# A change to a kernel

A Trainium2 kernel in Tile. Each change is traced through the code before it is run; then its result is given, and at the end why.

## The inputs

From the reference program:

~~~python
D_MODEL = 1024
BATCH = 1
SEQ = 2048
DEPTH = 1
GRID_W = 64
CTX_LEN = 256
D_MIX = D_MODEL
RET_DIM = 64
RET_WIDTH = D_MIX // 2
RET_HEADS = RET_WIDTH // RET_DIM
RWKV_DIM = 64
RWKV_WIDTH = D_MIX - RET_WIDTH
RWKV_HEADS = RWKV_WIDTH // RWKV_DIM
DECAY_LORA = 64
ICLR_LORA = 64
GATE_LORA = 128
CHUNK = 128
CONV_W = 3
N_EXPERTS = 16
EC_CAPACITY = 2
D_EXPERT = D_MODEL
ROPE_BASE = 10000.0
NORM_EPS = 1e-6
RWKV_GN_EPS = 64e-5
RET_COLS = 5 * RET_WIDTH
RWKV_SPLITS = (RWKV_WIDTH, RWKV_WIDTH, RWKV_WIDTH, DECAY_LORA, DECAY_LORA, ICLR_LORA, GATE_LORA, GATE_LORA)
RWKV_COLS = sum(RWKV_SPLITS)
D_IN = RET_COLS + RWKV_COLS
kernel_name = 'hybrid_retention_rwkv7_ecmoe_dit_layer'
_drawn_inputs = setup_inputs
def setup_inputs(seed: int = 0) -> dict:
    key = jax.random.key(seed)
    ks = jax.random.split(key, 24)
    nrm = lambda k, shape, s: s * jax.random.normal(k, shape, jnp.float32)
    L, D, W, E, F = DEPTH, D_MODEL, RWKV_WIDTH, N_EXPERTS, D_EXPERT
    return {
        'x': nrm(ks[0], (BATCH, SEQ, D), 1.0),
        'c': nrm(ks[1], (BATCH, D), 1.0),
        'ctx': nrm(ks[2], (BATCH, CTX_LEN, D), 1.0),
        'c_ctx': nrm(ks[3], (D,), 1.0),
        'w_mod': nrm(ks[4], (L, D, 6 * D), 0.5 * D ** -0.5),
        'b_mod': nrm(ks[5], (L, 6 * D), 0.02),
        'norm_gains': 1.0 + nrm(ks[6], (L, 4, D), 0.1),
        'w_in': nrm(ks[7], (L, D, D_IN), D ** -0.5),
        'rwkv_conv': jnp.array([0.3, 1.0, 0.3], jnp.float32)[None, :, None] + nrm(ks[8], (L, CONV_W, RWKV_COLS), 0.05),
        'rwkv_w0': jnp.linspace(-6.0, -1.0, W, dtype=jnp.float32) + nrm(ks[9], (L, 2, W), 0.1),
        'rwkv_w2': nrm(ks[10], (L, 2, DECAY_LORA, W), 0.5 * DECAY_LORA ** -0.5),
        'rwkv_a0': nrm(ks[11], (L, W), 0.1),
        'rwkv_a2': nrm(ks[12], (L, ICLR_LORA, W), 0.5 * ICLR_LORA ** -0.5),
        'rwkv_g2': nrm(ks[13], (L, 2, GATE_LORA, W), GATE_LORA ** -0.5),
        'rwkv_k_k': 0.85 + nrm(ks[14], (L, W), 0.05),
        'rwkv_k_a': 1.0 + nrm(ks[15], (L, W), 0.05),
        'rwkv_r_k': nrm(ks[16], (L, W), 0.1),
        'rwkv_lnx_w': 1.0 + nrm(ks[17], (L, W), 0.1),
        'rwkv_lnx_b': nrm(ks[18], (L, W), 0.02),
        'w_out': nrm(ks[19], (L, D_MIX, D), D_MIX ** -0.5),
        'w_router': nrm(ks[20], (L, D, E), D ** -0.5),
        'w_gate': nrm(ks[21], (L, E, D, F), D ** -0.5),
        'w_up': nrm(ks[22], (L, E, D, F), D ** -0.5),
        'w_down': nrm(ks[23], (L, E, F, D), F ** -0.5),
    }
def setup_inputs(seed=0):
    import zlib
    import numpy as np
    out = dict(_drawn_inputs(seed))
    spreads = {}
    factors = {'rwkv_lnx_b': 6.423}
    for name, (base, spread) in spreads.items():
        noise = np.random.default_rng([zlib.crc32(name.encode()), seed]).standard_normal(out[name].shape)
        drawn = base * np.exp(spread * noise) if base else spread * noise
        out[name] = __import__('jax').numpy.asarray(drawn.astype(out[name].dtype))
    for name, factor in factors.items():
        out[name] = (out[name] * factor).astype(out[name].dtype)
    return out
~~~

## The kernel

This version passes the check below. Parts that the changes do not touch are left out, as marked.

~~~python
from contextlib import ExitStack
import numpy as np
import concourse.bass as bass
import concourse.tile as tile
from concourse import mybir
from concourse._compat import with_exitstack
F32 = mybir.dt.float32
F32R = mybir.dt.float32r
BF16 = mybir.dt.bfloat16
I32 = mybir.dt.int32
AF = mybir.ActivationFunctionType
OP = mybir.AluOpType
AX = mybir.AxisListType
PSUM = bass.MemoryType.PSUM
D = 1024
T = 2048
TC = 256
HD = 64
W = 512
KT = 8
# ... lines 21 to 27 left out
def constants():
# ... lines 29 to 45 left out
    off = np.concatenate([(j // 16) < (t // 16), (j // 16) > (t // 16)], 1).astype(f)
# ... lines 47 to 65 left out
class K:
    pass
@with_exitstack
def body(ctx: ExitStack, tc, a, out, scratch, stop=None, only=None):
    nc = tc.nc
    g = K()
    consts = ctx.enter_context(tc.tile_pool(name="consts", bufs=1))
    ident = consts.tile([128, 128], F32, name="ident")
# ... lines 74 to 95 left out
        return bass.AP(tensor=ap.tensor, offset=ap.offset, ap=[[0, 128], [1, n]])
# ... lines 97 to 99 left out
    def columns_phase():
        with ExitStack() as es:
# ... lines 102 to 104 left out
            u.wp = es.enter_context(tc.tile_pool(name="uw", bufs=2))
# ... lines 106 to 109 left out
            u.pps = pps = es.enter_context(tc.tile_pool(name="up", bufs=1, space=PSUM))
# ... lines 111 to 123 left out
            for j in range(2):
                wm.append(pool.tile([128, KT, 256], F32, name="wm", bufs=2))
                nc.sync.dma_start(out=wm[j], in_=wv[:, :, 256 * j:256 * j + 256])
            raw = pool.tile([128, 128], F32, name="praw")
# ... lines 128 to 142 left out
            def normed(src, n, rows):
                xt = one.tile([128, D], F32, name="hx", bufs=3)
                for r0, ap in rows:
                    nc.sync.dma_start(out=xt[r0:r0 + ap.shape[0], :], in_=ap)
                junk = one.tile([128, D], BF16, name="hjunk")
                ss = one.tile([128, 1], F32, name="hss", bufs=4)
                nc.scalar.activation(junk[:n], xt[:n], AF.Square, accum_out=ss[:n])
                nc.scalar.activation(ss[:n], ss[:n], AF.Sqrt, scale=1.0 / D, bias=eps1[:n])
                nc.vector.reciprocal(ss[:n], ss[:n])
                nc.vector.tensor_scalar(xt[:n], xt[:n], ss[:n], None, op0=OP.mult)
                return xt
            def turned(tiles, n, k):
                pt = pps.tile([128, 512], F32, name="ht", bufs=2)
                for i, xt in enumerate(tiles):
                    nc.tensor.transpose(pt[:, i * n:(i + 1) * n], xt[:n, 128 * k:128 * k + 128], ident[:n, :n])
                return pt
# ... lines 159 to 177 left out
            def tiles_of(s, t0, m):
                src = ctx_d if s else x_d
                return [normed(src, 128, [(0, src[t0 + j:t0 + j + 128, :])]) for j in range(0, m, 128)]
            def new():
                return (big.tile([128, KT, WIDTH], F32R, name="hi"), big.tile([128, KT, WIDTH], F32R, name="lo"))
# ... lines 183 to 198 left out
            def prepare(segs):
                hi, lo = new()
                edges(segs, hi, lo)
                for s, t0, m, c in steps(segs):
                    xs = tiles_of(s, t0, m)
# ... lines 204 to 215 left out
            hi, lo = new()
            wait = pool.tile([128, KT, 768], F32, name="wait")
            spot = lambda s, t0: 0 if s else 256 + t0
            for s, t0, m, c in steps(PARTS[0]):
                xs = tiles_of(s, t0, m)
                for k in range(KT):
                    o = spot(s, t0)
                    nc.vector.tensor_copy(wait[:, k, o:o + m], turned(xs, 128, k)[:, :m])
            hx = normed(x_d, 4, [(0, x_d[511:513, :]), (2, x_d[1279:1281, :])])
            pt = pps.tile([128, 512], F32, name="pz", bufs=2)
            for j in range(8):
                if j >= 2:
                    wm.append(pool.tile([128, KT, 256], F32, name="wm", bufs=2))
# ... lines 229 to 251 left out
            for s, t0, m, c in steps(PARTS[0]):
                for k in range(KT):
                    o = spot(s, t0)
                    modulated(wait[:, k, o:o + m], k, s, hi[:, k, c:c + m], lo[:, k, c:c + m], m)
# ... lines 256 to 258 left out
            u.tp = es.enter_context(tc.tile_pool(name="ut", bufs=1))
# ... lines 260 to 263 left out
            for i, segs in enumerate(PARTS):
# ... lines 265 to 270 left out
                nxt = []
                u_cols(u, hi, lo, pieces, lambda: nxt.append(prepare(PARTS[i + 1])) if i + 1 < len(PARTS) else None)
                if nxt:
                    hi, lo = nxt[0]
                    mod_rows(u, range(8 * i, 8 * i + 8))
    MK = 2
    def mod_rows(u, pieces):
        for j in pieces:
            cols = slice(2048 + 256 * j, 2048 + 256 * j + 256)
            acc = u.tp.tile([128, 256], F32, name="macc")
# ... lines 281 to 297 left out
    def u_cols(u, hi, lo, pieces, between):
        wp, tp, pps, lnb = u.wp, u.tp, u.pps, u.lnb
# ... lines 300 to 303 left out
        def weights(*cols):
# ... lines 305 to 307 left out
            for k in range(0, KT, 2):
                raw = wp.tile([128, 2, 256], F32, name="wraw", bufs=2)
# ... lines 310 to 338 left out
        tp = sub.enter_context(tc.tile_pool(name="ul", bufs=1, reuse_waits="tile"))
# ... lines 340 to 346 left out
        for pi, (s, t0, n, _) in enumerate(pieces):
# ... lines 348 to 368 left out
        for pi, (s, t0, n, _) in enumerate(pieces):
# ... lines 370 to 383 left out
        tp = sub.enter_context(tc.tile_pool(name="uk", bufs=1, reuse_waits="tile"))
# ... lines 385 to 434 left out
        ps = pps.tile([128, 512], F32, name="pz", bufs=2)
# ... lines 436 to 458 left out
    def in_order(op):
        return lambda *args, **kw: tc.keep_in_program_order(op(*args, **kw))
    mm, turn = in_order(nc.tensor.matmul), in_order(nc.tensor.transpose)
    SLOTS = 14
    RAWS = 3
# ... lines 464 to 469 left out
    def rwkv():
        with ExitStack() as es:
            one = es.enter_context(tc.tile_pool(name="s1", bufs=1))
            pps = es.enter_context(tc.tile_pool(name="sp", bufs=1, space=PSUM))
# ... lines 474 to 481 left out
            Dn, Dt = (one.tile([128, 16, 64], F32, name=n) for n in ("D", "Dt"))
# ... lines 483 to 495 left out
            class Job:
# ... lines 497 to 500 left out
                def loads(self):
                    d, col = self.d, self.col
                    def load(src, x):
                        nc.sync.dma_start(out=x.rearrange("p (h t) -> p h t", h=4),
                                          in_=src[:, :, col:col + NB].rearrange("h p t -> p h t"))
                        return x
# ... lines 507 to 565 left out
                def corners(self, q):
                    d, xp = self.d, self.e[:, 0:512].rearrange("p (t j) -> p t j", j=32)
                    for b2 in range(2):
                        r0 = 64 * q + 32 * b2
                        src = self.ab[r0:r0 + 32, q].rearrange("p m h (y z t) -> p t y z (m h)", y=2, z=2)[:, :, b2]
# ... lines 571 to 623 left out
                def solve(self):
# ... lines 625 to 658 left out
                    for m in self.o2:
                        self.pt[m] = one.tile([128, 2, 4, C], F32, name="ptt", bufs=3)
                        for q in range(2):
                            ps = pps.tile([128, 4, 128], F32, name="pD", bufs=2)[:, :, 0:C]
                            for s in range(4):
                                for hh in range(2):
                                    mm(ps[H[hh], s, :], self.at[H[q], m, s, 64 * hh:64 * hh + 64],
                                       y[m][H[q], 2 * s + hh, :], start=True, stop=True)
                            act.copy(out=self.pt[m][:, q], in_=ps)
                        yield
                def chain(self):
# ... lines 670 to 672 left out
                    for m in self.o2:
                        for q in self.o2:
                            c = 2 * m + q
                            z = Z[d]
                            if z is not None:
                                for h in range(8):
                                    s, hh = h // 2, h % 2
                                    mm(pus[hh][H[q], s, :], self.pt[m][H[hh], q, s, :], z[H[hh], s, :],
# ... lines 681 to 684 left out
                            yield
                            if not (self.last and c == (0 if d else 3)):
                                for h in range(8):
                                    s, hh = h // 2, h % 2
                                    mm(pz[H[hh], s, :], self.bkt[m, q][:, s, 64 * hh:64 * hh + 64],
# ... lines 690 to 698 left out
                            yield
                            if not self.ctx:
                                for h in range(8):
                                    s, hh = h // 2, h % 2
                                    o = pys[hh][H[q], s, :]
                                    mm(o, self.r[H[hh], s, c, :], z[H[hh], s, :], start=True, stop=False)
                                    mm(o, self.rb[m, q][:, h, :], uv[:, q, m, hc(h)], start=False, stop=True)
                                if q == self.o2[1]:
                                    yo = one.tile([128, W], F32, name="yo", bufs=2)
                                    for hh in range(2):
                                        act.copy(out=by_hh(yo)[:, hh], in_=pys[hh])
                                    nc.sync.dma_start(out=self.store[128 * m:128 * m + 128, :], in_=yo)
                            yield
            jobs = []
            for i in range(9):
                for d in range(2):
# ... lines 715 to 720 left out
                    jobs.append(Job(d, col, g.v[t0:t0 + NB, :], y0, i == 0, i == 8))
            def ahead(job):
                r = {i: [] for i in range(20)}
                r[0].append(job.loads)
                r[AT_LOAD] += [job.loads_b, job.decays]
                r[AT_DEC].append(job.decays_b)
                for i, (m, q) in enumerate((m, q) for m in job.o2 for q in job.o2):
                    r[AT_PROD + i].append(lambda m=m, q=q: job.product(m, q))
                for q in range(2):
                    r[AT_DIAG + q].append(lambda q=q: job.corners(q))
                for i in range(3):
                    r[AT_INV + i].append(lambda i=i: job.inverses(5 * i, 5 * i + 5))
                for q in range(2):
                    r[AT_INV + 2 + q].append(lambda q=q: job.off_diagonal(q))
                for i, dst in enumerate((Dn, Dt)):
                    for q in range(2):
                        r.setdefault(AT_SPREAD + i, []).append(lambda dst=dst, q=q: job.spread(dst, q))
# ... lines 738 to 749 left out
            chain = iter(())
            for j, job in enumerate(jobs):
                nxt = ahead(jobs[j + 1]) if j + 1 < len(jobs) else {}
                job.values()
                solve = job.solve()
                for i in range(SLOTS):
                    next(chain, None)
# ... lines 757 to 759 left out
                    next(solve)
# ... lines 761 to 764 left out
                    for f in side.get(SLOTS + i, []) + nxt.get(i, []):
                        f()
                side = nxt
                chain = job.chain()
            for _ in chain:
                fill(F_END)
            for _ in columns:
                pass
    AT_LOAD, AT_DEC, AT_PROD, AT_DIAG, AT_INV, AT_SPREAD = 2, 4, 5, 9, 11, 14
    F_START, F_SLOT, F_CUT, F_END = 6, 7.8, 1, 8
    def ret_columns(es, stage):
        wp = es.enter_context(tc.tile_pool(name="rw", bufs=KT))
        pool = es.enter_context(tc.tile_pool(name="rp", bufs=2))
        pps = es.enter_context(tc.tile_pool(name="rps", bufs=1, space=PSUM))
# ... lines 779 to 792 left out
        def states(i, kx, k, v, S):
            ps = pps.tile([128, 2, 4, HD], F32, name="pr", bufs=1)
            for d in range(2):
                for h in range(8):
                    mm(ps[H[h % 2], d, h // 2, :], (kx, k)[d][:, hc(h)], v[:, hc(h)], start=True, stop=True)
            f = pool.tile([128, W], F32, name="ru")[:, 0:256]
            act.copy(out=f.rearrange("p (s e) -> p s e", e=HD), in_=ps[:, 0])
# ... lines 800 to 809 left out
        def raw_weights(j, k, raw):
            nc.sync.dma_start(out=raw, in_=wv[:, k, W * j:W * j + W])
            return raw
        def weights(raw):
            hi, lo = wp.tile([128, W], F32R, name="rwh"), wp.tile([128, W], F32R, name="rwl")
            act.copy(out=hi, in_=raw)
            vec.tensor_sub(lo, raw, hi.bitcast(F32))
            return hi, lo
# ... lines 818 to 828 left out
        nxt, raws = [], []
        for n, (j, kind, i) in enumerate(todo):
            if nxt:
                w, nxt = nxt, []
# ... lines 833 to 837 left out
            for k in range(KT):
                for z, (x, y) in enumerate(((0, 0), (0, 1), (1, 0))):
                    mm(ps, h[:, x, k, :], w[k][y], start=(k == 0 and z == 0), stop=(k == KT - 1 and z == 2))
                    if k < KT - 1 or z < 2:
                        yield
                if k == 0 and n + 1 < len(todo):
                    ahead = fetch(*todo[n + 1])
                if len(w) < KT:
                    w.append(weights(raws.pop(0)))
                if i == 0 and j < 4 and k:
                    nxt.append(weights(raws.pop(0)))
                lead = k if i == 0 else k - 8 if i == 1 else -9
                if j < 4 and 0 <= lead + RAWS < KT:
                    raws.append(raw_weights(j + 1, lead + RAWS, pool.tile([128, W], F32, name="rwr", bufs=RAWS)))
# ... lines 852 to 865 left out
            yield True
            if kind == "v":
                back = states(i, kx, kt, u, back)
                yield True
# ... lines 870 to 873 left out
    g.x1, g.h2 = scratch("s_x1", [T, D]), scratch("s_h2", [T, D])
    NT = T // 128
    late = ctx.enter_context(tc.tile_pool(name="late", bufs=1))
    logits = late.tile([128, NT, 16], F32, name="logits")
    def out_phase():
        with ExitStack() as es:
            one = es.enter_context(tc.tile_pool(name="o1", bufs=1))
            two = es.enter_context(tc.tile_pool(name="o2", bufs=2))
            pps = es.enter_context(tc.tile_pool(name="op", bufs=1, space=PSUM))
# ... lines 883 to 893 left out
            rows = {n: one.tile([128, D], F32, name="row_" + n) for n in ("gt", "sh2", "sc2")}
            lnw = one.tile([128, W], F32, name="lnw")
            wr = one.tile([128, KT, 16], F32, name="wr")
            wh = one.tile([128, KT, D], F32R, name="woh")
            wl = one.tile([128, KT, D], F32R, name="wol")
            def weights():
                nc.scalar.dma_start(out=wr, in_=a["w_router"].rearrange("l (k p) e -> p (l k) e", p=128))
                wo = a["w_out"].rearrange("l (k p) n -> p (l k) n", p=128)
                for k in range(KT):
                    raw = one.tile([128, D], F32, name=("xt", "h2", "hT")[k % 3])
                    nc.scalar.dma_start(out=raw, in_=wo[:, k, :])
                    nc.scalar.copy(out=wh[:, k, :], in_=raw)
                    nc.vector.tensor_sub(wl[:, k, :], raw, wh[:, k, :].bitcast(F32))
                for i, (name, src) in enumerate((("gt", g.mod[0:1, :]), ("sh2", g.mod[1:2, :]), ("sc2", g.mod[2:3, :]))):
                    nc.scalar.dma_start(out=rows[name], in_=bcast(src, D))
                gain = one.tile([128, D], F32, name="xt")
                nc.scalar.dma_start(out=gain, in_=bcast(gains[1:2, :], D))
                nc.gpsimd.tensor_mul(rows["gt"], rows["gt"], gain)
                gain = one.tile([128, D], F32, name="h2")
                nc.scalar.dma_start(out=gain, in_=bcast(gains[2:3, :], D))
                nc.vector.scalar_tensor_tensor(rows["sc2"], rows["sc2"], 1.0, gain, op0=OP.add, op1=OP.mult)
# ... lines 915 to 918 left out
            def head_norm(x, eps):
                sq = one.tile([128, 2, W], F32, name="sq")
                nc.scalar.activation(sq, x, AF.Square)
                ss = two.tile([128, 16], F32, name="ss")
                nc.vector.tensor_reduce(ss, h16(sq), axis=AX.X, op=OP.add)
                rstd(ss, 1.0 / HD, eps)
                nc.vector.tensor_mul(h16(x), h16(x), ss[:, :, None].to_broadcast([128, 16, HD]))
            def advance(S, i):
                f = two.tile([128, 4, HD], F32, name="kvf")
# ... lines 928 to 935 left out
            class Chunk:
                def __init__(self, i):
                    self.i, self.r = i, slice(128 * i, 128 * i + 128)
                def turns(self):
# ... lines 940 to 942 left out
                    for j, n in enumerate(("qT", "kT")):
                        ps = pps.tile([128, 4, 128], F32, name="pt", bufs=2)
                        for s in range(4):
                            turn(ps[:, s, :], u[:, W * j + 128 * s:W * j + 128 * s + 128], ident)
                        t = one.tile([128, 4, 128], F32, name=n)
                        nc.scalar.copy(out=t, in_=ps)
                        self.T.append(t)
                def scores(self):
                    qT, kT = self.T
                    self.qds = two.tile([128, 2, 4, 128], F32, name="qds")
# ... lines 953 to 955 left out
                    for hh in range(2):
                        ps = pps.tile([128, 4, 128], F32, name="pt", bufs=2)
                        for s in range(4):
                            mm(ps[:, s, :], kT[H[hh], s, :], qT[H[hh], s, :], start=True, stop=True)
                        self.sm.append(one.tile([128, 2, 4, 128], F32, name="sm", bufs=4))
                        nc.vector.tensor_mul(self.sm[hh], ps[:, None].to_broadcast([128, 2, 4, 128]), rm[:, :, hh])
                def loads(self):
                    r = self.r
                    u = two.tile([128, 3 * W], F32, name="vg")
                    nc.sync.dma_start(out=u, in_=g.ret[r, 2 * W:])
                    Sb = two.tile([128, 4, HD], F32, name="Sb")
                    nc.sync.dma_start(out=Sb.rearrange("p s e -> p (s e)"), in_=g.rb[self.i])
                    ys = two.tile([128, 2, W], F32, name="ys")
# ... lines 969 to 976 left out
                def outputs(self, d, Sf):
                    u, Sb, yr = *self.parts[:2], self.yr
                    S = Sb if d else Sf
                    py = pps.tile([128, 2, 512], F32, name="py", bufs=1)
                    pyv = py[:, :, 0:256].rearrange("p z (s d) -> p z s d", d=HD)
                    for s in range(4):
                        for hh in range(2):
                            for th in range(2):
                                o = pyv[H[th], hh, s, :]
                                ts = slice(64 * th, 64 * th + 64)
                                mm(o, self.qds[H[hh], d, s, ts], S[H[hh], s, :], start=True, stop=False)
                                mm(o, self.sm[hh][:, d, s, ts], u[:, hc(2 * s + hh)], start=False, stop=True)
                    nc.scalar.copy(out=yr[:, d, :].rearrange("p (s z d) -> p z s d", z=2, d=HD), in_=pyv)
                def gated(self):
                    u, Sb, ys, bon, gs = self.parts
                    yr = self.yr
                    self.lat = lat = one.tile([128, D], F32, name="lat")
# ... lines 994 to 1001 left out
                def split(self):
                    self.lh = lh = one.tile([128, KT, 128], F32R, name="lh")
                    self.ll = ll = one.tile([128, KT, 128], F32R, name="ll")
                    for j in range(2):
                        ps = pps.tile([128, 4, 128], F32, name="pb", bufs=2)
                        for s in range(4):
                            turn(ps[:, s, :], self.lat[:, 512 * j + 128 * s:512 * j + 128 * s + 128], ident)
                        js = slice(4 * j, 4 * j + 4)
                        nc.scalar.copy(out=lh[:, js], in_=ps)
                        nc.vector.tensor_sub(ll[:, js], ps, lh[:, js].bitcast(F32))
                def mix(self, j):
                    if j == 0:
                        self.pm = pps.tile([128, 2, 512], F32, name="pm", bufs=1)
                    for k in range(KT):
                        for z, (x, w) in enumerate(((self.lh, wh), (self.lh, wl), (self.ll, wh))):
                            mm(self.pm[:, j, :], x[:, k, :], w[:, k, 512 * j:512 * j + 512],
                               start=(k == 0 and z == 0), stop=(k == KT - 1 and z == 2))
                def norms(self):
                    xt = one.tile([128, D], F32, name="xt")
                    nc.sync.dma_start(out=xt, in_=x_d[self.r, :])
                    pmf = self.pm.rearrange("p j n -> p (j n)")
                    junk = one.tile([128, D], BF16, name="junk")
                    self.t = t = one.tile([128, D], F32, name="h2")
                    ss = two.tile([128, 1], F32, name="s1_")
                    nc.scalar.activation(junk, pmf, AF.Square, accum_out=ss)
                    rstd(ss, 1.0 / D, eps1)
                    nc.vector.scalar_tensor_tensor(t, pmf, ss, rows["gt"], op0=OP.mult, op1=OP.mult)
                    nc.vector.tensor_add(xt, xt, t)
                    nc.scalar.dma_start(out=g.x1[self.r, :], in_=xt)
                    ss = two.tile([128, 1], F32, name="s2_")
                    nc.scalar.activation(junk, xt, AF.Square, accum_out=ss)
                    rstd(ss, 1.0 / D, eps1)
                    nc.vector.scalar_tensor_tensor(t, xt, ss, rows["sc2"], op0=OP.mult, op1=OP.mult)
                    nc.gpsimd.tensor_add(t, t, rows["sh2"])
                    nc.scalar.dma_start(out=g.h2[self.r, :], in_=t)
                def route(self):
                    hT = one.tile([128, KT, 128], F32, name="hT")
                    for j in range(2):
                        ps = pps.tile([128, 4, 128], F32, name="pb", bufs=2)
                        for s in range(4):
                            turn(ps[:, s, :], self.t[:, 512 * j + 128 * s:512 * j + 128 * s + 128], ident)
                        nc.scalar.copy(out=hT[:, 4 * j:4 * j + 4], in_=ps)
                    pl = pps.tile([128, 16], F32, name="pb", bufs=2)
                    for k in range(KT):
                        mm(pl, hT[:, k, :], wr[:, k, :], start=(k == 0), stop=(k == KT - 1))
                    nc.vector.tensor_copy(logits[:, self.i, :], pl)
            ch = [Chunk(i) for i in range(NT)]
            on = lambda i: 0 <= i < NT
            for i in range(-2, NT + 1):
# ... lines 1051 to 1075 left out
                    weights()
    if only != "m":
        out_phase()
    else:
        d_ = scratch("s_logits", [128, NT * 16])
        nc.sync.dma_start(out=logits.rearrange("p t e -> p (t e)"), in_=d_)
    if stop == "o":
        d_ = scratch("s_logits", [128, NT * 16])
        nc.sync.dma_start(out=d_, in_=logits.rearrange("p t e -> p (t e)"))
        return
# ... lines 1086 to 1092 stand in the diff
            aux = keep.tile([128, E_, NT, 5], BF16, name="aux")
            pos = keep.tile([128, 2, 128], F32, name="pos")
            slots = keep.tile([128, CAP], BF16, name="slots")
            take = weights(es)
            first = [take(nc.gpsimd) for _ in range(5)]
            with tc.tile_pool(name="tk", bufs=1) as one, tc.tile_pool(name="tkp", bufs=1, space=PSUM) as pps:
                z = one.tile([128, D], F32, name="zero")
                nc.gpsimd.memset(z, 0.0)
                top = one.tile([128, 257], F32, name="top")
                nc.sync.dma_start(out=top, in_=a["c_top"])
                same, before, part = top[:, 0:128], top[:, 128:256], top[:, 256:257]
                ex = one.tile([128, NT, E_], F32, name="ex")
                red = one.tile([128, NT], F32, name="red")
                b16 = lambda x: x[:, :, None].to_broadcast([128, NT, E_])
                nc.vector.tensor_reduce(red, logits, axis=AX.X, op=OP.max)
                nc.vector.tensor_sub(ex, logits, b16(red))
                nc.scalar.activation(ex, ex, AF.Exp)
                nc.vector.tensor_reduce(red, ex, axis=AX.X, op=OP.add)
                nc.vector.reciprocal(red, red)
                nc.vector.tensor_mul(ex, ex, b16(red))
                row = one.tile([16, T], F32, name="row")
                for j in range(4):
                    ps = pps.tile([16, 4, 128], F32, name="pr", bufs=2)
                    for i in range(4):
                        nc.tensor.transpose(ps[:, i, :], ex[:, 4 * j + i, :], ident)
                    nc.scalar.copy(out=row[:, 512 * j:512 * j + 512], in_=ps.rearrange("p i t -> p (i t)"))
                G = one.tile([128, 256], F32, name="G")
                nc.sync.dma_start(out=G, in_=row.rearrange("p (s t) -> p s t", s=8))
                nc.sync.dma_start(out=g.acc.rearrange("(i p) d -> p i d", p=128),
                                  in_=z[:, None, :].to_broadcast([128, NT, D]))
                rest = one.tile([128, E_, NT], F32, name="rest")
                nc.vector.tensor_copy(rest, ex.rearrange("p t e -> p e t"))
                for j in range(3):
                    nc.vector.tensor_copy(aux[:, :, :, 2 + j], rest)
                    if j < 2:
                        nc.vector.tensor_sub(rest, rest, aux[:, :, :, 2 + j])
                nc.vector.tensor_copy(aux[:, :, :, 0], part[:, :, None].to_broadcast([128, E_, NT]))
                for i in range(NT):
                    nc.gpsimd.memset(aux[:, :, i, 1], float(i))
                nc.gpsimd.iota(slots, pattern=[[1, CAP]], base=1, channel_multiplier=0,
                               allow_small_or_imprecise_dtypes=True)
                thr = one.tile([128, 1], I32, name="thr")
                nc.vector.memset(thr, 0)
                junk = one.tile([128, 256], F32, name="tjunk")
                bits = one.tile([128, 3], I32, name="bits")
                for i in range(3):
                    nc.vector.memset(bits[:, i:i + 1], (i + 1) << 28)
                for bit in range(28, -1, -2):
                    tr = one.tile([128, 3], I32, name="trial", bufs=2)
                    nc.vector.tensor_tensor(tr, bits, thr.to_broadcast([128, 3]), op=OP.bitwise_or)
                    cnt = one.tile([128, 3], F32, name="cnt", bufs=2)
                    for i in range(3):
                        nc.vector.tensor_scalar(junk, G, tr[:, i:i + 1].bitcast(F32), 0.0, op0=OP.is_ge, op1=OP.add,
                                                accum_out=cnt[:, i:i + 1])
                    ps = pps.tile([128, 3], F32, name="pc", bufs=2)
                    nc.tensor.matmul(ps, same, cnt, start=True, stop=True)
                    if bit:
                        nc.vector.tensor_scalar(bits, bits, 2, None, op0=OP.logical_shift_right)
                    ok = one.tile([128, 3], I32, name="ok", bufs=2)
                    nc.vector.tensor_scalar(ok, ps, float(CAP), None, op0=OP.is_ge)
                    for i in range(3):
                        nc.vector.copy_predicated(thr, ok[:, i:i + 1], tr[:, i:i + 1])
                th = thr.bitcast(F32)
                gt = one.tile([128, 256], F32, name="gt")
                eq = one.tile([128, 256], F32, name="eq")
                n = one.tile([128, 2], F32, name="n")
                nc.vector.tensor_scalar(gt, G, th, 0.0, op0=OP.is_gt, op1=OP.add, accum_out=n[:, 0:1])
                nc.vector.tensor_scalar(eq, G, th, 0.0, op0=OP.is_equal, op1=OP.add, accum_out=n[:, 1:2])
# ... lines 1161 to 1164 left out
                nc.vector.tensor_scalar(need, ps[:, 0:1], -1.0, float(CAP), op0=OP.mult, op1=OP.add)
# ... lines 1166 to 1169 left out
                nc.vector.tensor_tensor_scan(cum, ones, eq, 0.0, OP.mult, OP.add)
                nc.vector.tensor_scalar(cum, cum, need, None, op0=OP.is_le)
# ... lines 1172 to 1174 left out
                nc.vector.tensor_tensor_scan(cum, ones, sel, 0.0, OP.mult, OP.add)
# ... lines 1176 to 1179 left out
                nc.vector.scalar_tensor_tensor(sel, cum, offs, sel, op0=OP.add, op1=OP.mult)
                for j in range(2):
                    ps = pps.tile([128, 128], F32, name="pr", bufs=2)
                    nc.tensor.transpose(ps, sel[:, 128 * j:128 * j + 128], ident)
                    nc.vector.tensor_copy(pos[:, j, :], ps)
            experts(es, aux, pos, slots, first, take)
    def weights(es):
        wp = es.enter_context(tc.tile_pool(name="ew", bufs=3))
        hp_ = es.enter_context(tc.tile_pool(name="eh", bufs=5))
        gate_w = a["w_gate"].rearrange("l e (k p) f -> p (l e) k f", p=128)
        up_w = a["w_up"].rearrange("l e (k p) f -> p (l e) k f", p=128)
        down_w = a["w_down"].rearrange("l e (k p) d -> p (l e) k d", p=128)
        def sources():
            for e in range(E_):
                for j in range(4):
                    for w in (gate_w, up_w):
                        yield w[:, e, :, 256 * j:256 * j + 256], KT
                for j in range(4):
                    yield down_w[:, e, 2 * j:2 * j + 2, :], 2
        left = sources()
        def take(engine):
            src, n = next(left)
            v = lambda x: x.rearrange("p (a b) -> p a b", a=n)
            raw = wp.tile([128, 2048], F32, name="ewr")
            nc.sync.dma_start(out=v(raw), in_=src)
            h = hp_.tile([128, 2048], F32R, name="ewh")
            l = hp_.tile([128, 2048], F32R, name="ewl")
            for i in range(2):
                s = slice(1024 * i, 1024 * i + 1024)
                nc.scalar.copy(out=h[:, s], in_=raw[:, s])
                engine.tensor_sub(l[:, s], raw[:, s], h[:, s].bitcast(F32))
            return v(h), v(l)
        return take
    def experts(es, aux, pos, slots, first, take):
# ... lines 1214 to 1284 stand in the diff
                wg, wu = split(), split()
                for i in range(2):
                    fs = slice(128 * i, 128 * i + 128)
                    pg = pps.tile([128, CAP], F32, name="pg", bufs=2)
                    for k in range(KT):
                        passes(pg, [w[:, k, fs] for w in wg], (st.hi[:, k, :], st.lo[:, k, :]), k == 0, k == KT - 1)
                    sg = two.tile([128, CAP], F32, name="sg")
                    nc.scalar.activation(sg, pg, AF.Silu)
                    pu = pps.tile([128, CAP], F32, name="pu", bufs=2)
                    for k in range(KT):
                        passes(pu, [w[:, k, fs] for w in wu], (st.hi[:, k, :], st.lo[:, k, :]), k == 0, k == KT - 1)
                    nc.vector.tensor_mul(sg, sg, pu)
# ... lines 1297 to 1304 stand in the diff
                for i in range(2):
                    f = 2 * j + i
                    for t in range(2):
# ... lines 1308 to 1337 stand in the diff
       "w_gate", "w_up", "w_down"]
_OUTS = [((1, 2048, 1024), 'float32')]
def kernel(**inputs):
    import concourse.bacc as _bacc
    from concourse.bass_utils import run_bass_kernel_spmd as _run
    nc = _bacc.Bacc("TRN2", target_bir_lowering=False, num_devices=1)
    arrays, args = {}, {}
    for name in INS:
        arr = np.ascontiguousarray(inputs[name])
# ... lines 1347 to 1355 left out
    with tile.TileContext(nc) as tc:
        body(tc, args, out.rearrange("b t d -> (b t) d"),
             lambda name, shape, dt=F32: tc.dram_tile(list(shape), dt, name=name))
    r = _run(nc, [arrays], core_ids=[0])
    return r.results[0]["out_0_dram"]
~~~

## The check

Each version is built for the chip and then run in the instruction-level simulator with its race detector on. The run must end, and the outputs must be finite and agree with the reference within bounds. A version can fail by a data race, a semaphore race, a deadlock, NaN or inf, wrong values, a read of memory that it has not written, or a refusal by the build. The simulator fills memory that was never written with NaN and refuses most reads of bytes that still belong to an earlier tile. Tile gives a tile its slot at its first write; tiles of one tag take their slots in the order in which the code first writes them, while other ready work may be reordered; a deadlock over slots is found when the kernel is built.

## Change 1, to the kernel above

~~~diff
--- before.py
+++ after.py
@@ -1086,7 +1086,7 @@
     g.acc = scratch("s_acc", [T, D])
     E_ = 16
     CAP = 256
-    LAST = 3
+    LAST = 4
     def moe_phase():
         with ExitStack() as es:
             keep = es.enter_context(tc.tile_pool(name="mk", bufs=1))
@@ -1214,71 +1214,86 @@
         two = es.enter_context(tc.tile_pool(name="e2", bufs=2))
         pps = es.enter_context(tc.tile_pool(name="ep", bufs=1, space=PSUM))
         split = lambda: first.pop(0) if first else take(nc.vector)
-        def choose(e):
-            st = K()
+        def marks(e):
             oh = two.tile([128, NT, CAP], BF16, name="oh", bufs=1)
             for i in range(NT):
                 nc.vector.tensor_scalar(oh[:, i, :], slots, pos[:, i % 2, 8 * e + i // 2:8 * e + i // 2 + 1], None,
                                         op0=OP.is_equal)
-            st.idx, st.gate, xs = [], [], []
+            return oh
+        def gather(ap, idx, name):
+            x = two.tile([128, D], F32, name=name, bufs=3 if name[0] == "f" else 2)
+            nc.gpsimd.indirect_dma_start(out=x, out_offset=None, in_=ap,
+                                         in_offset=bass.IndirectOffsetOnAxis(ap=idx[:, :1], axis=0))
+            return x
+        def scatter(ap, idx, x, **kw):
+            nc.gpsimd.indirect_dma_start(out=ap, out_offset=bass.IndirectOffsetOnAxis(ap=idx[:, :1], axis=0),
+                                         in_=x, in_offset=None, **kw)
+        def chosen():
+            st = K()
+            st.idx, st.gate, st.x = [], [], []
             st.hi = two.tile([128, KT, CAP], F32R, name="xh")
             st.lo = two.tile([128, KT, CAP], F32R, name="xl")
-            for j in range(2):
-                ps = pps.tile([128, 256], F32, name="pg", bufs=2)
-                for i in range(NT):
-                    nc.tensor.matmul(ps[:, 0:5], oh[:, i, 128 * j:128 * j + 128], aux[:, e, i, :],
-                                     start=(i == 0), stop=(i == NT - 1))
-                p5 = two.tile([128, 5], F32, name="p5")
-                nc.vector.tensor_copy(p5, ps[:, 0:5])
-                own = f"_{e}" if e >= E_ - LAST else ""
-                idx = two.tile([128, 1], I32, name=f"idx{j}{own}", bufs=1 if own else 2)
-                nc.vector.scalar_tensor_tensor(idx, p5[:, 1:2], 128.0, p5[:, 0:1], op0=OP.mult, op1=OP.add)
-                xr = two.tile([128, D], F32, name="xr")
-                nc.gpsimd.indirect_dma_start(out=xr, out_offset=None, in_=g.h2,
-                                             in_offset=bass.IndirectOffsetOnAxis(ap=idx[:, :1], axis=0))
-                gate = two.tile([128, 1], F32, name=f"gate{j}")
-                nc.vector.tensor_add(gate, p5[:, 2:3], p5[:, 3:4])
-                nc.vector.tensor_add(gate, gate, p5[:, 4:5])
-                st.idx.append(idx)
-                st.gate.append(gate)
-                xs.append(xr)
-            for j in range(2):
-                for k in range(0, KT, 2):
-                    ps = pps.tile([128, 2, 128], F32, name="pg", bufs=2)
-                    for i in range(2):
-                        nc.tensor.transpose(ps[:, i, :], xs[j][:, 128 * (k + i):128 * (k + i) + 128], ident)
-                    h = st.hi[:, k:k + 2, 128 * j:128 * j + 128]
-                    nc.scalar.copy(out=h, in_=ps)
-                    nc.vector.tensor_sub(st.lo[:, k:k + 2, 128 * j:128 * j + 128], ps, h.bitcast(F32))
             return st
+        def choose(st, e, oh, j):
+            ps = pps.tile([128, 256], F32, name="pg", bufs=2)
+            for i in range(NT):
+                mm(ps[:, 0:5], oh[:, i, 128 * j:128 * j + 128], aux[:, e, i, :], start=(i == 0), stop=(i == NT - 1))
+            p5 = two.tile([128, 5], F32, name="p5")
+            nc.vector.tensor_copy(p5, ps[:, 0:5])
+            idx = two.tile([128, 1], I32, name=f"idx{j}")
+            nc.vector.scalar_tensor_tensor(idx, p5[:, 1:2], 128.0, p5[:, 0:1], op0=OP.mult, op1=OP.add)
+            st.x.append(gather(g.h2, idx, "xr"))
+            gate = two.tile([128, 1], F32, name=f"gate{j}")
+            nc.vector.tensor_add(gate, p5[:, 2:3], p5[:, 3:4])
+            nc.vector.tensor_add(gate, gate, p5[:, 4:5])
+            st.idx.append(idx)
+            st.gate.append(gate)
+        def turned(st, j, *ks):
+            for k in ks:
+                ps = pps.tile([128, 2, 128], F32, name="pg", bufs=2)
+                for i in range(2):
+                    turn(ps[:, i, :], st.x[j][:, 128 * (k + i):128 * (k + i) + 128], ident)
+                h = st.hi[:, k:k + 2, 128 * j:128 * j + 128]
+                nc.scalar.copy(out=h, in_=ps)
+                nc.vector.tensor_sub(st.lo[:, k:k + 2, 128 * j:128 * j + 128], ps, h.bitcast(F32))
         def passes(ps, x, y, first, last):
             for z, (p, q) in enumerate(((x[0], y[0]), (x[0], y[1]), (x[1], y[0]))):
-                nc.tensor.matmul(ps, p, q, start=first and z == 0, stop=last and z == 2)
+                mm(ps, p, q, start=first and z == 0, stop=last and z == 2)
         gt2 = two.tile([128, D], F32, name="gt2", bufs=1)
         nc.sync.dma_start(out=gt2, in_=bcast(g.mod[3:4, :], D))
-        def normed(y, x):
+        def normed(y, x, engine):
             junk = two.tile([128, D], BF16, name="fj", bufs=1)
             ss = two.tile([128, 1], F32, name="fs")
             nc.scalar.activation(junk, y, AF.Square, accum_out=ss)
             nc.scalar.activation(ss, ss, AF.Sqrt, scale=1.0 / D, bias=eps1)
             nc.vector.reciprocal(ss, ss)
             nc.vector.scalar_tensor_tensor(y, y, ss, gt2, op0=OP.mult, op1=OP.mult)
-            nc.gpsimd.tensor_add(y, y, x)
-        def whole():
-            for i in range(NT):
+            engine.tensor_add(y, y, x)
+        loaded, normal, left = [], [], list(range(NT))
+        def whole(more):
+            for r, y in normal:
+                nc.sync.dma_start(out=out[r, :], in_=y)
+            normal.clear()
+            for r, y, x in loaded:
+                normed(y, x, nc.gpsimd)
+                normal.append((r, y))
+            loaded.clear()
+            if more and left:
+                i = left.pop(0)
                 r = slice(128 * i, 128 * i + 128)
-                y, x = (two.tile([128, D], F32, name=n) for n in ("fy", "fx"))
+                y, x = (two.tile([128, D], F32, name=n, bufs=3) for n in ("fy", "fx"))
                 nc.sync.dma_start(out=y, in_=g.acc[r, :])
                 nc.sync.dma_start(out=x, in_=g.x1[r, :])
-                normed(y, x)
-                yield
-                nc.sync.dma_start(out=out[r, :], in_=y)
-        every = iter(())
-        redo = []
-        st = choose(0)
+                loaded.append((r, y, x))
+        oh = marks(0)
+        st = chosen()
+        for j in range(2):
+            choose(st, 0, oh, j)
+        for j in range(2):
+            turned(st, j, 0, 2, 4, 6)
         for e in range(E_):
-            if e == E_ - LAST:
-                every = whole()
+            late = e >= E_ - LAST
+            nxt = chosen() if e + 1 < E_ else None
             hh = two.tile([128, KT, CAP], F32R, name="hh", bufs=1)
             hl = two.tile([128, KT, CAP], F32R, name="hl", bufs=1)
             for j in range(4):
@@ -1297,8 +1312,12 @@
                     f = 2 * j + i
                     nc.scalar.copy(out=hh[:, f, :], in_=sg)
                     nc.vector.tensor_sub(hl[:, f, :], sg, hh[:, f, :].bitcast(F32))
-                next(every, None)
-            nxt = choose(e + 1) if e + 1 < E_ else None
+                    if j == 2 and nxt:
+                        choose(nxt, e + 1, oh, i)
+                if j == 1 and e + 1 < E_:
+                    oh = marks(e + 1)
+                if late:
+                    whole(True)
             po = [pps.tile([128, 512], F32, name=f"po{i}", bufs=1) for i in range(4)]
             for j in range(4):
                 wd = split()
@@ -1308,30 +1327,33 @@
                         x = [h[:, f, 128 * t:128 * t + 128] for h in (hh, hl)]
                         for d in range(2):
                             passes(po[2 * t + d], x, [w[:, i, 512 * d:512 * d + 512] for w in wd], f == 0, f == KT - 1)
-                if j % 2:
-                    next(every, None)
+                    for n in ((f,), (6, 7), ())[max(f - 5, 0)] if nxt else ():
+                        turned(nxt, n // 4, 2 * (n % 4))
+                if late and j < 2:
+                    whole(False)
+                if late and j == 1:
+                    old = [gather(g.acc, idx, "fy") for idx in st.idx]
+                    x1 = [gather(g.x1, idx, "fx") for idx in st.idx]
             for t in range(2):
-                y = two.tile([128, D], F32, name="ye")
+                y = old[t] if late else two.tile([128, D], F32, name="ye")
                 for d in range(2):
-                    nc.vector.tensor_scalar(y[:, 512 * d:512 * d + 512], po[2 * t + d], st.gate[t], None, op0=OP.mult)
-                nc.gpsimd.indirect_dma_start(out=g.acc, out_offset=bass.IndirectOffsetOnAxis(ap=st.idx[t][:, :1], axis=0),
-                                             in_=y, in_offset=None, compute_op=OP.add)
-                if e >= E_ - LAST:
-                    redo.append(st.idx[t])
+                    o, p = y[:, 512 * d:512 * d + 512], po[2 * t + d]
+                    if late:
+                        nc.vector.scalar_tensor_tensor(o, p, st.gate[t], o, op0=OP.mult, op1=OP.add)
+                    else:
+                        nc.vector.tensor_scalar(o, p, st.gate[t], None, op0=OP.mult)
+                if not late:
+                    scatter(g.acc, st.idx[t], y, compute_op=OP.add)
+                    continue
+                if nxt:
+                    scatter(g.acc, st.idx[t], y)
+                normed(y, x1[t], nc.vector)
+                scatter(out, st.idx[t], y)
             if not e:
-                gpf = two.tile([128, D], F32, name="fy")
+                gpf = two.tile([128, D], F32, name="fy", bufs=3)
                 nc.sync.dma_start(out=gpf, in_=bcast(gains[3:4, :], D))
                 nc.gpsimd.tensor_mul(gt2, gt2, gpf)
             st = nxt
-        for _ in every:
-            pass
-        for idx in redo:
-            y, x = (two.tile([128, D], F32, name=n) for n in ("fy", "fx"))
-            off = bass.IndirectOffsetOnAxis(ap=idx[:, :1], axis=0)
-            nc.gpsimd.indirect_dma_start(out=x, out_offset=None, in_=g.x1, in_offset=off)
-            nc.gpsimd.indirect_dma_start(out=y, out_offset=None, in_=g.acc, in_offset=off)
-            normed(y, x)
-            nc.gpsimd.indirect_dma_start(out=out, out_offset=off, in_=y, in_offset=None)
     moe_phase()
 INS = ["x", "c", "ctx", "c_ctx", "w_mod", "b_mod", "norm_gains", "w_in", "rwkv_conv", "rwkv_w0", "rwkv_w2", "rwkv_a0",
        "rwkv_a2", "rwkv_g2", "rwkv_k_k", "rwkv_k_a", "rwkv_r_k", "rwkv_lnx_w", "rwkv_lnx_b", "w_out", "w_router",
~~~

### Trace

1. Hunks in order.
 - `LAST` goes from 3 to 4, so experts 12 to 15 become late.
 - `choose` is split into `marks`, `gather`, `chosen`, `choose` and `turned`, and `scatter` is added. Tags are `oh`, `xh`, `xl`, `p5`, `idx0/1`, `gate0/1`, `xr` and PSUM `pg`.
 - The per-expert `idx` tags with `own` are removed.
 - `passes` uses `mm`, kept in program order.
 - `normed` takes an engine. `whole` becomes a three-stage queue, with `fy` and `fx` at three buffers.
 - Row selection moves to j == 1 (`marks`) and j == 2 (`choose`) of the gate/up loop. Transposes move into the down loop.
 - Late experts gather `g.acc` and `g.x1`, add on VectorE, and scatter to `g.acc` and `out`. The final redo loop is removed.

2. Names. `mm` and `turn` are bound in `body` before `experts` runs. `late` is assigned inside `experts`, so it is local there and does not disturb the pool of that name. `left` in `experts` is separate from the generator in `weights`. `oh` for expert 1 is assigned at e=0, j=1, and read at j=2. For e=15 `nxt` is None, and `choose` is guarded by `and nxt`.

3. Do the transposes cover the whole of `st.hi`? The index `max(f - 5, 0)` gives `(f,)` for f = 0..5, `(6, 7)` for f = 6 and `()` for f = 7. So n runs over 0..7, giving j = n//4 and k = 0, 2, 4, 6 for each half. All 8 by 256 columns are written before the next expert reads them.

4. Slots of the selection tags. `idx0` has two buffers. Expert e+1 writes one during e, and expert e+2 writes at e+1, j=2, after the last scatter of e has used its index. `gate0/1`, `xh` and `xl` follow the same cadence. `xr` takes two tiles per expert, both consumed in the down loop before the next `choose`. `oh` has one slot, and its readers at e-1, j=2 precede `marks` at e, j=1. No cycle appears.

5. PSUM. `pg` 2, `pu` 2 and `po0..3` 4 make eight banks. A transpose between two `po` passes lands in a `pg` bank, so it cannot clear the written-bits of an open `po` group.

6. Can a stale row of `whole` overwrite a newer scatter to `out`? At e=12: j=0 loads A; j=1 norms A and loads B; j=2 stores A, norms B, loads C; j=3 stores B, norms C, loads D. Down j=0 stores C and norms D; j=1 stores D. All four rows are stored in program order before `scatter(out, ...)`, and Tile orders overlapping DRAM accesses. Four experts by four rows is 16 = `NT`, so `left` empties at e=15, j=3.

7. Are values complete? A row loaded at e=14 holds experts 0..13, because `if nxt: scatter(g.acc, st.idx[t], y)` stored 12 and 13. Later experts rewrite their tokens from the gathered sum. Expert 15 needs no store to `g.acc`, since nobody reads it afterwards. The two halves of one expert name distinct tokens, so gathering both before scattering loses nothing.

8. In-place use. `scatter(g.acc, ..., y)` reads `y`, then `normed(y, ...)` rewrites it; this write after read on a tile is tracked. The late `scalar_tensor_tensor` takes one PSUM tensor and one SBUF tensor, within VectorE's limit of one PSUM input.

9. Slots of `fy`. D takes A's slot after A's store. `old[0]` and `old[1]` take the slots of B and C, both stored by down j=0. `fx` tiles are freed by the add. Program order is a feasible schedule, so no deadlock is visible.

10. Space. `fy` and `fx` each grow from 2 to 3 tiles of 4096 bytes, adding 8192 bytes per partition. Is there room? Pools alive together in `experts`:
 - `mk`: `aux` 16·16·5·2 = 2560, `pos` 1024, `slots` 512: 4096.
 - `ew`: 3·8192 = 24576.
 - `eh`: 2 tags · 5 · 8192 = 81920.
 - `e2`: `oh` 8192, `xh` 16384, `xl` 16384, `hh` 8192, `hl` 8192, `xr` 8192, `gt2` 4096, `fj` 2048, `sg` 2048, `ye` 8192, `fy` 12288, `fx` 12288: 106496.
 
 The sum is 217088. Outside stand `logits` at 1024 and `ident` at 512, giving 218624 before small tiles and unseen constants.

11. The limit. The Trainium skill's SBUF page gives 224 KiB active per partition on trn2, less 16 KiB of DMA-descriptor scratch: about 208 KiB, or 212992 bytes. Indirect DMAs from GpSimd are used here, so the scratch is needed. The new total is over by at least 5632 bytes.

12. Does the same count contradict the passing code? There it gives 218624 − 8192 = 210432, which leaves 2560 for the small tiles (`p5`, `idx`, `gate`, `fs`) and the unseen constants. That fits. The removed `own` index tags free only tens to hundreds of bytes. `ye` keeps its 8192 because experts 0..11 still use it, and the `tk` pool is already closed and counts nothing. Nothing printed frees 5632 bytes.

13. Weighing. Dataflow, slot order and DRAM order close on the printed lines. The space total does not: it exceeds usable SBUF on every schedule and is met at build, before anything runs. The remaining doubt is whether the builder's actual reserve is the full 16 KiB. The forecast is a refusal by the build for lack of SBUF space.

Verdict before the run: the build refuses it (chance of passing: 16 in 100).

### Result

The version was refused by the build.

~~~text
ValueError: Not enough space for pool "e2" with 104.375 kb per partition, max_allocated=0 in MemoryType.SB. There was 97.90625 kb per partition left
  Pool allocated at kernel.py:1214
  line 1379, in kernel: body(tc, args, out.rearrange("b t d -> (b t) d"),
~~~

## Trying a fix

Steps 10 and 11 found it: the 106496 bytes of "e2" plus 384 of small tiles are the message's 104.375 kb, against 97.90625 left. A repair must free 6.46875 kb; returning "fy" and "fx" to two buffers frees 8, and each new tile follows the store two back.

~~~diff
--- before.py
+++ after.py
@@ -1222,5 +1222,5 @@
             return oh
         def gather(ap, idx, name):
-            x = two.tile([128, D], F32, name=name, bufs=3 if name[0] == "f" else 2)
+            x = two.tile([128, D], F32, name=name)
             nc.gpsimd.indirect_dma_start(out=x, out_offset=None, in_=ap,
                                          in_offset=bass.IndirectOffsetOnAxis(ap=idx[:, :1], axis=0))
@@ -1282,5 +1282,5 @@
                 i = left.pop(0)
                 r = slice(128 * i, 128 * i + 128)
-                y, x = (two.tile([128, D], F32, name=n, bufs=3) for n in ("fy", "fx"))
+                y, x = (two.tile([128, D], F32, name=n) for n in ("fy", "fx"))
                 nc.sync.dma_start(out=y, in_=g.acc[r, :])
                 nc.sync.dma_start(out=x, in_=g.x1[r, :])
@@ -1351,5 +1351,5 @@
                 scatter(out, st.idx[t], y)
             if not e:
-                gpf = two.tile([128, D], F32, name="fy", bufs=3)
+                gpf = two.tile([128, D], F32, name="fy")
                 nc.sync.dma_start(out=gpf, in_=bcast(gains[3:4, :], D))
                 nc.gpsimd.tensor_mul(gt2, gt2, gpf)
~~~

Pool "e2" falls to 96.375 kb, 1.53125 below the limit. In `whole` the store of A precedes the load of C, so two slots suffice; C and D are stored before `old` is gathered, and both `old` tiles are scattered before the next expert's loads. No slot cycle follows. The risk left is a fault that the refusal hid, in the indirect DRAM order or the new program order of the matmuls. Chance of passing: 83 in 100.

The patched version passed the check.

The pass confirms the space cure, and the simulator found no race or deadlock in the rest of the change; it was not run on a chip. The patch cures the fault, giving up the third `fy` and `fx` buffers: C's loads now wait for A's slots. The cause's "each new tile follows the store two back" is too wide: `fx` tiles are never stored; their slots free after the add.

## Why change 1 failed

Tile sums each tag as its size times `bufs`, with small tiles padded to 32 bytes per partition, so a pool's size does not depend on the schedule. The rule comes from Tile; the limit agrees with the Trainium skill's SBUF page. Before the change, two buffers for `fy` and `fx` kept the pool at 98880 bytes, including 192 for the `own` index tiles, 1376 under the space left.

On a chip. The build refuses this version, so no program exists and nothing reaches a chip.

The trace in hindsight. The forecast was right, and steps 10 and 11 decided it. Step 11's excess of "at least 5632" is a true lower bound; the message gives 6624. The further 992 bytes are 384 of small tiles in `e2` and, with the full 16 KiB reserved, 608 held outside it, mostly in tiles whose lines would be among those left out, so the printed lines do not settle step 13's doubt about the reserve. Steps 3 to 8 met their first run in the patched version, which passed. With two buffers `old` takes the slots of C and D.

To carry over. When a change raises `bufs`, adds a tag or widens a tile in a nearly full SBUF, sum every live pool in bytes, each tag as its largest tile times `bufs` with small tiles padded to 32, against about 208 KiB per partition. Without `offset=`, credit a tag only when it vanishes, its `bufs` falls or its largest tile shrinks.
